# Adding the position codes to token tiles 4 to 15 by accumulating DMA from the gpsimd queue instead of VectorE adds, with new completion semaphores

A Trainium2 kernel in raw Bass, reviewed for correctness before it was run.

## The reference

~~~python
import jax, jax.numpy as jnp
from jax import lax
import numpy as np
D_MODEL = 1024
BATCH = 1
SEQ = 2048
DEPTH = 1
CTX_LEN = 256
GRID_W = 64
EXPAND = 2
MIX_WIDTH = EXPAND * D_MODEL
HGRN_WIDTH = MIX_WIDTH // 2
FOURIER_WIDTH = MIX_WIDTH - HGRN_WIDTH
HGRN_HEAD_DIM = 128
HGRN_HEADS = HGRN_WIDTH // HGRN_HEAD_DIM
FOURIER_GROUPS = 4
FOURIER_GROUP_DIM = FOURIER_WIDTH // FOURIER_GROUPS
IN_WIDTH = 5 * HGRN_WIDTH + 2 * FOURIER_WIDTH
CHUNK = 32
POS_BASE = 10000.0
EPS = 1e-6
F_MIN = 1e-6
kernel_name = "hybrid_hgrn2_fnet_prefix"
F32 = jnp.float32
def rmsnorm(x, w):
    xf = x.astype(F32)
    y = xf * lax.rsqrt(jnp.mean(xf * xf, axis=-1, keepdims=True) + EPS)
    return (y * w.astype(F32)).astype(x.dtype)
def sincos_2d(length, dim):
    rows = length // GRID_W
    row = jnp.repeat(jnp.arange(rows, dtype=F32), GRID_W)
    col = jnp.tile(jnp.arange(GRID_W, dtype=F32), rows)
    quarter = dim // 4
    omega = jnp.power(POS_BASE, -jnp.arange(quarter, dtype=F32) / quarter)
    def axis_code(p):
        ang = p[:, None] * omega[None, :]
        return jnp.concatenate([jnp.sin(ang), jnp.cos(ang)], axis=-1)
    return jnp.concatenate([axis_code(row), axis_code(col)], axis=-1)
def to_heads(t):
    return t.reshape(t.shape[:-1] + (HGRN_HEADS, HGRN_HEAD_DIM))
def split_proj(p):
    a = HGRN_WIDTH
    return jnp.split(p, [a, 2 * a, 3 * a, 4 * a, 5 * a, 5 * a + FOURIER_WIDTH], axis=-1)
def layer_lower_bounds(lower_bounds):
    p = jax.nn.softmax(lower_bounds.astype(F32), axis=1)
    return jnp.cumsum(p, axis=1) - p[:, :1]
def forget_gate(z, lb):
    z = z.astype(F32)
    lb = lb.reshape(HGRN_HEADS, HGRN_HEAD_DIM)
    k = (1.0 - lb) * jax.nn.sigmoid(-z)
    log_f = jnp.log(jnp.maximum(1.0 - k, F_MIN))
    return k, log_f
def chunk_scan(q, k, v, log_f, s0):
    b_, length, h, _ = q.shape
    dv = v.shape[-1]
    n = length // CHUNK
    def blocks(t):
        return t.reshape(b_, n, CHUNK, h, t.shape[-1]).transpose(1, 0, 3, 2, 4)
    tri = jnp.tril(jnp.ones((CHUNK, CHUNK), dtype=bool))[:, :, None]
    def step(state, inp):
        qc, kc, vc, gc = inp
        bcum = jnp.cumsum(gc, axis=2)
        o_inter = jnp.einsum("bhtd,bhde->bhte", qc * jnp.exp(bcum), state)
        rel = jnp.where(tri, bcum[:, :, :, None, :] - bcum[:, :, None, :, :], 0.0)
        decay = jnp.where(tri, jnp.exp(rel), 0.0)
        scores = jnp.einsum("bhtd,bhsd,bhtsd->bhts", qc, kc, decay)
        o_intra = jnp.einsum("bhts,bhse->bhte", scores, vc)
        b_end = bcum[:, :, -1:, :]
        state = state * jnp.exp(b_end)[:, :, 0, :, None] + jnp.einsum(
            "bhsd,bhse->bhde", kc * jnp.exp(b_end - bcum), vc)
        return state, o_inter + o_intra
    s_final, o = lax.scan(step, s0, (blocks(q), blocks(k), blocks(v), blocks(log_f)))
    return o.transpose(1, 0, 3, 2, 4).reshape(b_, length, h, dv), s_final
def final_state(k, v, log_f):
    bcum = jnp.cumsum(log_f, axis=1)
    w = k * jnp.exp(bcum[:, -1:] - bcum)
    return jnp.einsum("bthd,bthe->bhde", w, v)
def fourier_mix(u, w_four, b_four):
    b_, length, _ = u.shape
    ug = u.astype(F32).reshape(b_, length, FOURIER_GROUPS, FOURIER_GROUP_DIM)
    spec = jnp.fft.fftn(ug, axes=(1, 3), norm="ortho").real
    y = jnp.einsum("blgc,gcd->blgd", spec, w_four.astype(F32)).reshape(b_, length, FOURIER_WIDTH)
    return (y + b_four.astype(F32)).astype(u.dtype)
def mix_stream(h, w_in, lb_f, lb_b, s0_f, s0_b, hn_w, w_four, b_four, w_out):
    p = h @ w_in
    i_in, z_f, z_b, q_in, gate_a, u_f, gate_f = split_proj(p)
    v = to_heads(i_in).astype(F32)
    q = jax.nn.silu(to_heads(q_in).astype(F32))
    k_f, g_f = forget_gate(to_heads(z_f), lb_f)
    k_b, g_b = forget_gate(to_heads(z_b), lb_b)
    o_f, s_f = chunk_scan(q, k_f, v, g_f, s0_f)
    flip = lambda t: jnp.flip(t, axis=1)
    o_b, s_b = chunk_scan(flip(q), flip(k_b), flip(v), flip(g_b), s0_b)
    o = o_f + flip(o_b)
    o = o * lax.rsqrt(jnp.mean(o * o, axis=-1, keepdims=True) + EPS)
    o = o * hn_w.astype(F32).reshape(HGRN_HEADS, HGRN_HEAD_DIM)
    y_a = o.reshape(h.shape[:-1] + (HGRN_WIDTH,)).astype(h.dtype) * jax.nn.silu(gate_a)
    y_f = fourier_mix(u_f, w_four, b_four) * jax.nn.silu(gate_f)
    out = jnp.concatenate([y_a, y_f], axis=-1) @ w_out
    return out, s_f, s_b
def context_final_states(h, w_in, lb_f, lb_b):
    p = h @ w_in[:, :3 * HGRN_WIDTH]
    i_in, z_f, z_b = jnp.split(p, [HGRN_WIDTH, 2 * HGRN_WIDTH], axis=-1)
    v = to_heads(i_in).astype(F32)
    k_f, g_f = forget_gate(to_heads(z_f), lb_f)
    k_b, g_b = forget_gate(to_heads(z_b), lb_b)
    flip = lambda t: jnp.flip(t, axis=1)
    return final_state(k_f, v, g_f), final_state(flip(k_b), flip(v), flip(g_b))
def setup_inputs(seed: int = 0) -> dict:
    key = jax.random.key(seed)
    ks = jax.random.split(key, 14)
    d = D_MODEL
    nrm = lambda k, s: jax.random.normal(k, s, dtype=F32)
    return {
        "x": nrm(ks[0], (BATCH, SEQ, d)),
        "c": nrm(ks[1], (BATCH, d)),
        "ctx": nrm(ks[2], (BATCH, CTX_LEN, d)),
        "c_ctx": nrm(ks[3], (d,)),
        "norm_w": 1.0 + 0.02 * nrm(ks[4], (DEPTH, d)),
        "w_ada": 0.5 * d ** -0.5 * nrm(ks[5], (DEPTH, d, 3 * d)),
        "b_ada": 0.01 * nrm(ks[6], (DEPTH, 3 * d)),
        "w_in": d ** -0.5 * nrm(ks[7], (DEPTH, d, IN_WIDTH)),
        "lower_bounds": 1.0 + 0.1 * nrm(ks[8], (2, DEPTH, HGRN_WIDTH)),
        "hgrn_norm_w": 1.0 + 0.02 * nrm(ks[9], (DEPTH, HGRN_WIDTH)),
        "w_fourier": FOURIER_GROUP_DIM ** -0.5 * nrm(ks[10], (DEPTH, FOURIER_GROUPS, FOURIER_GROUP_DIM, FOURIER_GROUP_DIM)),
        "b_fourier": 0.01 * nrm(ks[11], (DEPTH, FOURIER_WIDTH)),
        "w_out": MIX_WIDTH ** -0.5 * nrm(ks[12], (DEPTH, MIX_WIDTH, d)),
        "final_norm_w": 1.0 + 0.02 * nrm(ks[13], (d,)),
    }
def reference(x, c, ctx, c_ctx, norm_w, w_ada, b_ada, w_in, lower_bounds, hgrn_norm_w,
              w_fourier, b_fourier, w_out, final_norm_w):
    b_, length, d = x.shape
    x = x + sincos_2d(length, d).astype(x.dtype)[None]
    lbs = layer_lower_bounds(lower_bounds)
    sc = jax.nn.silu(c)
    scc = jax.nn.silu(c_ctx)
    zero = jnp.zeros((b_, HGRN_HEADS, HGRN_HEAD_DIM, HGRN_HEAD_DIM), dtype=F32)
    for l in range(DEPTH):
        shift, scale, gate = jnp.split(sc @ w_ada[l] + b_ada[l], 3, axis=-1)
        shift_c, scale_c, gate_c = jnp.split(scc @ w_ada[l] + b_ada[l], 3, axis=-1)
        hc = rmsnorm(ctx, norm_w[l]) * (1.0 + scale_c) + shift_c
        if l < DEPTH - 1:
            out_c, s_f, s_b = mix_stream(hc, w_in[l], lbs[0, l], lbs[1, l], zero, zero,
                                         hgrn_norm_w[l], w_fourier[l], b_fourier[l], w_out[l])
        else:
            s_f, s_b = context_final_states(hc, w_in[l], lbs[0, l], lbs[1, l])
        hx = rmsnorm(x, norm_w[l]) * (1.0 + scale[:, None]) + shift[:, None]
        out_x, _, _ = mix_stream(hx, w_in[l], lbs[0, l], lbs[1, l], s_f, s_b,
                                 hgrn_norm_w[l], w_fourier[l], b_fourier[l], w_out[l])
        x = x + gate[:, None] * out_x
        if l < DEPTH - 1:
            ctx = ctx + gate_c * out_c
    return rmsnorm(x, final_norm_w)
_drawn_inputs = setup_inputs
def setup_inputs(seed=0):
    import zlib
    import numpy as np
    out = dict(_drawn_inputs(seed))
    spreads = {}
    factors = {'ctx': 51.148,
     'c_ctx': 64.0,
     'norm_w': 8.0,
     'b_ada': 8.0,
     'hgrn_norm_w': 27.864,
     'b_fourier': 51.017,
     'final_norm_w': 7.815}
    for name, (base, spread) in spreads.items():
        noise = np.random.default_rng([zlib.crc32(name.encode()), seed]).standard_normal(out[name].shape)
        drawn = base * np.exp(spread * noise) if base else spread * noise
        out[name] = __import__('jax').numpy.asarray(drawn.astype(out[name].dtype))
    for name, factor in factors.items():
        out[name] = (out[name] * factor).astype(out[name].dtype)
    return out
~~~

## The kernel before

This version passed the check below.

Parts that the change does not touch are left out, as marked.

~~~python
from contextlib import ExitStack
from dataclasses import dataclass
import concourse.bass as bass
import numpy as np
from concourse import mybir
from concourse.alu_op_type import AluOpType as ALU
F32 = mybir.dt.float32
F32R = mybir.dt.float32r
U8 = mybir.dt.uint8
ACT = mybir.ActivationFunctionType
AX = mybir.AxisListType
P = 128
D = 1024
SEQ = 2048
CTX = 256
GRID_W = 64
KT = D // P
HEADS = 8
HG = HEADS * P
FG = 4
FC = 256
FW = FG * FC
MIX = HG + FW
NT = SEQ // P
GRP = 512
NG = SEQ // GRP
TPG = GRP // P
EPS = 1e-6
F_MIN = 1e-6
COL_I, COL_ZF, COL_ZB, COL_Q, COL_GA, COL_U, COL_GF = (HG * 0, HG, 2 * HG, 3 * HG, 4 * HG, 5 * HG, 5 * HG + FW)
DMA = 16
def mm3(nc, out, st_hi, st_lo, mv_hi, mv_lo, start, stop):
    nc.tensor.matmul(out, st_hi, mv_hi, start=start, stop=False)
    nc.tensor.matmul(out, st_hi, mv_lo, start=False, stop=False)
    return nc.tensor.matmul(out, st_lo, mv_hi, start=False, stop=stop)
def wait_count(engine, sem, n):
    if n > 0:
        engine.wait_ge(sem, n)
def row_on_all(ap_1d, n):
    return ap_1d.rearrange("(o n) -> o n", o=1).to_broadcast([P, n])
class Room:
# ... lines 42 to 52 left out
    def sb(self, name, shape, dt=F32):
        return self.stack.enter_context(self.nc.sbuf_tensor(f"{self.stage}_{name}", shape, dt))
# ... lines 55 to 59 left out
    def ps(self, name, shape=(P, GRP), dt=F32):
        return self.stack.enter_context(self.nc.psum_tensor(f"{self.stage}_{name}", list(shape), dt))
    def sem(self, name):
        s = self.stack.enter_context(self.nc.semaphore(f"{self.stage}_{name}"))
        self.sems.append(s)
        return s
PIECES = {
# ... lines 67 to 72 left out
OF_NEXT = ("query", "key_f", "key_b")
OF_THIS = ("gate_f", "gate_a")
W = 256
H_GROUP = KT * GRP * 4
N_BLOCKS = HG // W
KB = 1024
WORK = 78 * KB
HALF_LINE = 64
@dataclass
class Handover:
# ... lines 83 to 90 left out
    gate_out: object
    product: object
    evacuated: object
    stored: list
    masks_in: object
    mid_here: object
    wave_fills: int
    first_fills: int
    all_fills: int
    keys_stored: int
    queries_stored: int
    all_stored: int
def front(nc, block, r, work, spare, bank, x_rows, ctx_rows, w_ada, w_in, conds, b_ada, b_ada_cols, norm_w_cols, bounds_cols, row_codes, col_code, masks_in,
          ident, masks, one_minus_lb, h_base, h_hi, h_lo, states, value_rows, tokens, waves_even, waves_odd, waves_mid, middle, middle_col, pair_stored, mid_here, pieces, gate_row):
    H = D // 2
    CT = CTX // P
    NB = N_BLOCKS
    HC = KT * CTX * 4
    VALUE_BLOCK = (0, 1, 5, 14)
    BLOCK_V3, BLOCK_F, BLOCK_Q = 6, 12, 13
    HOME = (0, 1, 0, 0, 0, 0, 1, 1, 1, 1, 1, 1, 0, 1, 0)
    def block_c(h):
        return 2 + h if h < 3 else 4 + h
    EVENS, ODDS = 3, 2
    EVEN_N, ODD_N = (HALF + 2) // EVENS, HALF // ODDS
    E_STEPS, STEPS = EVENS * KT, (EVENS + ODDS) * KT
    FILLS = [*((0, f) for f in range(KT + 1)), (1, KT), *((1, f) for f in range(KT)), (2, KT), (2, 0), (3, KT), *((2, f) for f in range(1, KT))]
    WAVE_FILL = len(FILLS)
    FIRST_FILL = WAVE_FILL + (EVENS + ODDS) * FG
    UNITS = 3 * NG
    LAST_FILL = FIRST_FILL + UNITS
    WAVE_STORE = 3 * KT
    FIRST_STORE = WAVE_STORE + (EVENS + ODDS) * FG
    LAST_STORE = FIRST_STORE + UNITS
    WAVE_BANKS = (0, 1, 2, 3, 5, 6, 7)
# ... lines 126 to 131 left out
    T_FILLS = NG * KT
    E_ALL = T_FILLS + KT
    TILES = NT + CT
# ... lines 135 to 142 left out
    TMP = 3
# ... lines 144 to 199 left out
    (cleared, ident_done, consts_set, silu_done, exp_done, lb_done, row_done, rows_copied, vec_done, vec_added, mod_ready, coded, sq_done, root_done,
     inv_done, normed, turned, modulated, split_hi, split_done) = (r.sem(n) for n in (
         "cleared", "ident_done", "consts_set", "silu_done", "exp_done", "lb_done", "row_done", "rows_copied", "vec_done", "vec_added", "mod_ready", "coded",
         "sq_done", "root_done", "inv_done", "normed", "turned", "modulated", "split_hi", "split_done"))
    (hi_done, lo_done, product, evacuated, gate_row_done, gate_added, z_done, sig_done, key_done, gate_raw, scan_done,
# ... lines 205 to 213 left out
    token_here = [r.sem(f"token_here{i}") for i in range(4)]
    ada_view = w_ada[0].rearrange("(k p) n -> p k n", p=P)
    w_view = w_in[0].rearrange("(k p) n -> p k n", p=P)
    token_rows = value_rows.rearrange("(t p) n -> p t n", p=P)
    PAIRS = 2 * KT
    def step_of(s):
        odd = s >= E_STEPS
        j, k = divmod(s - E_STEPS if odd else s, KT)
        return odd, j, k
    def wait_step(engine, s):
        odd, j, k = step_of(s)
        if odd and k == KT - 1:
            engine.wait_ge(product, WAVE_FILL + FG * (EVENS + j + 1))
        else:
            engine.wait_ge(step_done, s + 1 - (j if odd else 0))
    def slot(s):
        odd = s >= E_STEPS
        return token_hi[odd][s % 4], token_raw[odd][s % 4], token_lo[odd][s % 4]
    def loaded_columns(s):
        odd, j, k = step_of(s)
        return ODD_N if odd else min(EVEN_N, HALF - j * EVEN_N)
    @block.gpsimd
    def _(pool):
        pool.memset(ident[:], 0.0).then_inc(cleared, 1)
        pool.wait_ge(cleared, 1)
        pool.affine_select(out=ident[:], in_=ident[:], compare_op=ALU.not_equal, fill=1.0, base=0,
                           pattern=[[-1, P]], channel_multiplier=1).then_inc(ident_done, 1)
        pool.memset(there[:, GRP:GRP + 1], 0.0).then_inc(row_set, 1)
        for i in range(PAIRS):
            at, k = i // KT * GRP, i % KT
            pool.wait_ge(paired, i + 1)
            pool.dma_start(tokens[0][k * P:(k + 1) * P, at:at + GRP], both[i % 2][:]).then_inc(pair_stored[i % 2], DMA)
            pool.dma_start(tokens[1][k * P:(k + 1) * P, at:at + GRP], here[i % 2][:]).then_inc(pair_stored[i % 2], DMA)
        for i in range(2):
            pool.wait_ge(pair_stored[i], PAIRS * DMA)
        pool.wait_ge(mid_stored, EVENS * DMA)
        pool.dma_start(mid_rows[:], waves_mid[0:FG, :]).then_inc(mid_here, DMA)
        pool.dma_start(mid_low_rows[:], waves_mid[FG:2 * FG, :]).then_inc(mid_here, DMA)
        pool.wait_ge(mid_here, 2 * DMA)
        pool.tensor_tensor(mid_rows[:], mid_rows[:], mid_low_rows[:], ALU.add).then_inc(mid_folded, 1)
        pool.wait_ge(mid_folded, 1)
        pool.tensor_tensor(mid_half[:, 0:GRP], mid_rows[:, 0:GRP], mid_rows[:, HALF:GRP:-1], ALU.add)
        pool.tensor_copy(mid_half[:, GRP:GRP + 1], mid_rows[:, GRP:GRP + 1]).then_inc(mid_folded, 1)
        pool.wait_ge(mid_folded, 2)
        pool.tensor_tensor(mid_rows[:, 0:GRP], mid_rows[:, 0:GRP], mid_rows[:, HALF:GRP:-1], ALU.subtract).then_inc(mid_folded, 1)
        pool.wait_ge(mid_folded, 3)
        pool.tensor_tensor(mid_rows[:, GRP:GRP + W], mid_half[:, 0:W], mid_half[:, GRP:W:-1], ALU.add)
        pool.tensor_tensor(mid_rows[:, GRP + W:HALF], mid_half[:, 0:W], mid_half[:, GRP:W:-1], ALU.subtract)
        pool.memset(mid_st[:].bitcast(F32), 0.0).then_inc(mid_cleared, 1)
        pool.wait_ge(mid_ready, 1)
        pool.dma_start(middle[0:FG, :], mid_st[0:FG, :].bitcast(F32)).then_inc(mid_here, DMA)
        pool.dma_start(middle[FG:2 * FG, :], mid_st[2 * MID_AT:2 * MID_AT + FG, :].bitcast(F32)).then_inc(mid_here, DMA)
        pool.dma_start(middle_col, mid_half[:, W:W + 1]).then_inc(mid_here, DMA)
    @block.sync
    def _(sp):
        def load_x(t):
            if t >= NT:
                at = (t - NT) * P
                sp.dma_start(xs[t][:], ctx_rows[at:at + P, :]).then_inc(x_in[t], DMA)
            else:
                at = t * P
                sp.dma_start(xs[t][:], x_rows[at:at + P, :]).then_inc(x_in[t], DMA)
                sp.dma_start(rows[t][:], row_codes[at:at + P, :]).then_inc(x_in[t], DMA)
        def load_mod(k):
            sp.dma_start(w_mod[k][:], w_ada[0][k * P:(k + 1) * P, 0:2 * D]).then_inc(w_mod_in[k], DMA)
        def load_block(at, p):
            wait_count(sp, lo_done, p)
            sp.dma_start(raw[:], w_view[:, :, at:at + W]).then_inc(w_here, DMA)
        def load_forget(h, p):
            wait_count(sp, lo_done, p)
            for d, c in enumerate((COL_ZF, COL_ZB)):
                sp.dma_start(raw[:, :, d * P:(d + 1) * P], w_view[:, :, c + h * P:c + (h + 1) * P]).then_inc(w_here, DMA)
        def load_gate(j):
            at = 2 * D + j * W
            if j in (0, 2):
# ... lines 289 to 292 left out
            wait_count(sp, gate_out, j * DMA)
            sp.dma_start(gate_part[:], b_ada[0:1, at:at + W]).then_inc(gate_bias_in, DMA)
        def store_gate(j):
            sp.wait_ge(gate_added, j + 1)
            sp.dma_start(gate_row[:, j * W:(j + 1) * W], gate_part[:]).then_inc(gate_out, DMA)
        def load_wave_weights(k):
            if k >= 4:
                sp.wait_ge(w_low_done, k - 3)
            sp.dma_start(w_raw[k % 4][:].rearrange("p g c -> p (g c)"), w_in[0][k * P:(k + 1) * P, COL_U:COL_U + FW]).then_inc(w_raw_here[k % 4], DMA)
        def load_tokens(s):
            odd, j, k = step_of(s)
# ... lines 304 to 308 left out
            sp.dma_start(slot(s)[1][:, 0:n], tokens[odd][k * P:(k + 1) * P, at:at + n]).then_inc(token_here[s % 4], DMA)
        sp.dma_start(cond[:], conds).then_inc(cond_in, DMA)
        load_x(0)
        load_mod(0)
        load_x(1)
        load_mod(1)
        load_x(2)
        load_mod(2)
        load_x(3)
        load_mod(3)
        load_block(COL_I, 0)
        for k in range(KT // 2, KT):
            load_mod(k)
        for t in range(4, 8):
            load_x(t)
        for t in range(8, 12):
            sp.wait_ge(coded, t - 3)
            load_x(t)
        for t in range(NT, TILES):
            load_x(t)
        sp.wait_ge(turned, KT)
        for t in range(12, NT):
            sp.wait_ge(coded, t - 3)
            load_x(t)
        load_block(COL_I + W, VALUE_BLOCK[1])
        for h in range(3):
            load_forget(h, block_c(h))
        load_block(COL_I + 2 * W, VALUE_BLOCK[2])
        load_block(COL_I + 3 * W, BLOCK_V3)
        for h in range(3, HEADS):
            load_forget(h, block_c(h))
        for i in range(2):
            sp.wait_ge(pair_stored[i], PAIRS * DMA)
        load_wave_weights(0)
        load_wave_weights(1)
# ... lines 344 to 368 left out
    def _(v):
        def code(t):
            v.wait_ge(x_in[t], 2 * DMA)
            nc.vector.tensor_tensor(xs[t][:, 0:H], xs[t][:, 0:H], rows[t][:], ALU.add)
            nc.vector.tensor_tensor(xs[t][:, H:D], xs[t][:, H:D], col[:], ALU.add).then_inc(coded, 1)
        def norm(t):
            v.wait_ge(root_done, t + 1)
            nc.vector.reciprocal(stat[:, t, 2:3], stat[:, t, 1:2]).then_inc(inv_done, 1)
            v.wait_ge(inv_done, t + 1)
            nc.vector.tensor_scalar(xs[t][:], xs[t][:], stat[:, t, 2:3], None, ALU.mult).then_inc(normed, 1)
        def split_rows(g):
            for k in range(KT):
                e = g * KT + k
                v.wait_ge(modulated, e + 1)
                nc.vector.tensor_copy(h_hi[g][:, k, :], tmp[e % TMP][:]).then_inc(split_hi, 1)
                v.wait_ge(split_hi, e + 1)
                nc.vector.tensor_tensor(h_lo[g][:, k, :], tmp[e % TMP][:], h_hi[g][:, k, :].bitcast(F32),
# ... lines 386 to 402 left out
        def weigh(h):
# ... lines 404 to 409 left out
            v.wait_ge(key_done, m + 1)
            nc.vector.tensor_scalar(gate[:], key[:], -1.0, 1.0, ALU.mult, ALU.add).then_inc(gate_raw, 1)
            v.wait_ge(gate_raw, 2 * m + 1)
            nc.vector.tensor_scalar(gate[:], gate[:], F_MIN, None, ALU.max).then_inc(gate_raw, 1)
# ... lines 414 to 420 left out
        def add_gate_bias(j):
            v.wait_ge(gate_row_done, j + 1)
            v.wait_ge(gate_bias_in, (j + 1) * DMA)
            nc.vector.tensor_tensor(gate_part[:], ps_gate[0:1, 0:W], gate_part[:], ALU.add).then_inc(gate_added, 1)
        def pair_tokens(i):
            b, g, k = i % 2, i // KT, i % KT
            wait_count(v, pair_stored[b], i // 2 * 2 * DMA)
            wait_count(v, paired, i)
            nc.vector.tensor_tensor(here[b][:], h_hi[g][:, k, :].bitcast(F32), h_lo[g][:, k, :].bitcast(F32), ALU.add)
            if g:
                nc.vector.tensor_tensor(there[:, GRP:GRP + 1], h_hi[3][:, k, 0:1].bitcast(F32), h_lo[3][:, k, 0:1].bitcast(F32), ALU.add)
            nc.vector.tensor_tensor(there[:, 0:GRP], h_hi[3 - g][:, k, :].bitcast(F32), h_lo[3 - g][:, k, :].bitcast(F32),
                                    ALU.add).then_inc(summed, 1)
            v.wait_ge(summed, i + 1)
            if i == 0:
# ... lines 436 to 438 left out
        def fold_wave_weights(k):
# ... lines 440 to 448 left out
            nc.vector.tensor_tensor(w_odd[k][:, :, 1:P], left, right, ALU.subtract)
            nc.vector.tensor_tensor(w_fold[k][:, :, 1:P], left, right, ALU.add).then_inc(w_folded, 1)
        def wave_weights_low(k):
            v.wait_ge(w_high_done, k + 1)
# ... lines 453 to 461 left out
        def tokens_low(s):
# ... lines 463 to 466 left out
            if not odd and n < EVEN_N:
                nc.vector.tensor_copy(high[:, n:EVEN_N], h_hi[2][:, k, 0:EVEN_N - n])
                nc.vector.tensor_copy(low[:, n:EVEN_N], h_lo[2][:, k, 0:EVEN_N - n])
            nc.vector.tensor_tensor(low[:, 0:n], whole[:, 0:n], high[:, 0:n].bitcast(F32), ALU.subtract).then_inc(token_low_done, 1)
        nc.vector.memset(silu_wide[:], 0.0).then_inc(wide_cleared, 1)
# ... lines 472 to 481 left out
        v.wait_ge(lb_done, 4)
        nc.vector.tensor_scalar(one_minus_lb[:], lb_inv[:], -1.0, 1.0, ALU.mult, ALU.add).then_inc(lb_done, 1)
        v.wait_ge(lb_done, 5)
        v.wait_ge(consts_set, 2)
        v.wait_ge(col_in, P // GRID_W * DMA)
        code(0)
        for t in range(1, 4):
            code(t)
            norm(t - 1)
        norm(3)
        split_block(VALUE_BLOCK[0], 1)
        v.wait_ge(vec_done, 1)
        nc.vector.tensor_tensor(vec[:].rearrange("p (i c) s -> p i c s", i=TPG), ps_vec,
                                bias[:].rearrange("p (i c o) -> p i c o", i=TPG, o=1).to_broadcast([P, TPG, TPG, 2]), ALU.add).then_inc(vec_added, 1)
        v.wait_ge(vec_added, 1)
        nc.vector.tensor_copy(mod_add[:], vec[:, 0:KT, :])
        nc.vector.scalar_tensor_tensor(mod_mul[:], vec[:, KT:2 * KT, :], 1.0,
                                       nw[:].rearrange("p (n o) -> p n o", o=1).to_broadcast([P, KT, 2]),
                                       ALU.add, ALU.mult).then_inc(mod_ready, 1)
        split_rows(0)
        code(4)
        for t in range(5, 8):
            code(t)
            norm(t - 1)
        code(8)
        norm(7)
        split_rows(1)
        for t in range(9, 12):
            code(t)
            norm(t - 1)
        code(12)
        norm(11)
        split_rows(2)
        for t in range(13, NT):
            code(t)
            norm(t - 1)
        norm(NT - 1)
        for t in range(NT, TILES):
            norm(t)
        split_rows(3)
        split_context()
        v.wait_ge(split_done, E_ALL)
        split_block(VALUE_BLOCK[1], 2)
        v.wait_ge(product, fill_of(0, KT) + 1)
        split_block(block_c(0), 4)
        pair_tokens(0)
        pair_tokens(1)
        v.wait_ge(z_done, 1)
        split_block(block_c(1), 6)
# ... lines 531 to 574 left out
        split_block(BLOCK_Q, 23, P)
        add_gate_bias(0)
        add_gate_bias(1)
        mid_rows_low()
        v.wait_ge(product, FIRST_FILL + 2 * NG)
        split_block(VALUE_BLOCK[3], 26)
        add_gate_bias(2)
        add_gate_bias(3)
    @block.scalar
    def _(act):
        def root(t):
            if t < NT:
                act.wait_ge(coded, t + 1)
            else:
                act.wait_ge(x_in[t], DMA)
            wait_count(act, sq_done, t)
            nc.scalar.activation(junk[:], xs[t][:], ACT.Square, accum_out=stat[:, t, 0:1]).then_inc(sq_done, 1)
            act.wait_ge(sq_done, t + 1)
            nc.scalar.activation(stat[:, t, 1:2], stat[:, t, 0:1], ACT.Sqrt, scale=1.0 / D, bias=eps[:, 0:1]).then_inc(root_done, 1)
        def copy_rows():
            act.wait_ge(row_done, 1)
            nc.scalar.activation(rows_sc[:], bank[1][:], ACT.Copy).then_inc(rows_copied, 1)
        def modulate_rows(g):
            for k in range(KT):
                e = g * KT + k
# ... lines 600 to 680 left out
        def leave_state(h):
# ... lines 682 to 686 left out
            for d in range(2):
                act.dma_start(states[d][h * P:(h + 1) * P, :], state[:, d, :]).then_inc(s_out, DMA)
        act.dma_start(bias[:], b_ada_cols[:, 0:2 * KT]).then_inc(small_in, DMA)
        act.dma_start(nw[:], norm_w_cols).then_inc(small_in, DMA)
        act.dma_start(lb_in[:], bounds_cols).then_inc(small_in, DMA)
        for half in range(P // GRID_W):
            act.dma_start(col[half * GRID_W:(half + 1) * GRID_W, :], col_code).then_inc(col_in, DMA)
        act.dma_start(masks[:], masks_in).then_inc(masks_in_sem, DMA)
        act.wait_ge(cond_in, DMA)
        nc.scalar.activation(silu[:], cond[:], ACT.Silu).then_inc(silu_done, 1)
# ... lines 697 to 993 left out
BASE = 8
MID = BASE // 2
LEVELS = (BASE, 16, 32, 64)
MASKED = 3
def score_masks():
    s, t = np.arange(P)[:, None], np.arange(P)[None, :]
    masks = np.zeros((P, 2, MASKED, P), np.uint8)
# ... lines 1001 to 1023 left out
def heads(nc, block, r, front_room, work, spare, bank, handed, w_in, one_minus_lb, ident, masks, h_hi, h_lo, states, value_rows, scratch, o_rows):
    PROD, OPS, GATED, CHAIN, TOT = 8, 6, 7, 5, 5
    KEYS_T, INC, OUT = 6, 7, 8
    BANK_OF = (1, 2, 2, 2)
    PARTS = [slice(at, at + 32) for at in range(0, P, 32)]
    PIECE_SLOT = (0, 1, 0, 1, 0)
    PIECES_OF = [[(name, h + 1) for name in OF_NEXT] + [(name, h) for name in OF_THIS] for h in range(HEADS - 2)]
    PIECES_OF += [[(name, HEADS - 1) for name in OF_NEXT] + [("gate_f", HEADS - 2)],
                  [("gate_a", HEADS - 2)] + [(name, HEADS - 1) for name in OF_THIS]]
    EIGHT = (0, 1, 3, 4, 5, 7, 8, 9)
    SLOTS_OF = [[tuple(range(10))] * NG] * (HEADS - 2) + [[EIGHT] * NG, [EIGHT] * (NG - 1) + [()]]
    FIRST_PIECE = [sum(map(len, PIECES_OF[:h])) for h in range(HEADS + 1)]
    FIRST_UNIT = [NG * n for n in FIRST_PIECE]
    HC, VALUES, QUERY_W, RAW, GATE_W, OUT_ROWS, LITTLE = (work + i * KB for i in (60, 44, 28, 0, 8, 24, 76))
# ... lines 1038 to 1081 left out
    LOADS = 3
# ... lines 1083 to 1103 left out
    def next_step(h, g):
        return (h, g + 1) if g < NG - 1 else (h + 1, 0)
    def tile(ap, t):
        return ap[:, t * P:(t + 1) * P]
    def outputs(pe, h, g):
        n, b = NG * h + g, g % 2
        for d in range(2):
            wait_count(pe, copied[d], MASKED * n + MASKED)
            wait_count(pe, chained[d], CHAIN * n + TPG)
            for t in range(TPG):
                before = t if d == 0 else TPG - 1 - t
# ... lines 1115 to 1132 left out
    def chain(v, h, g):
        n = NG * h + g
        for j in range(TPG):
            for d in range(2):
# ... lines 1137 to 1141 left out
                nc.vector.scalar_tensor_tensor(state[d][:, j + 1, :], state[d][:, j, :], total_of(d, P)[:, j:j + 1],
                                               ps[d][1][:, t, :], ALU.mult, ALU.add).then_inc(chained[d], 1)
    @block.gpsimd
    def _(pool):
# ... lines 1146 to 1169 left out
    def _(sp):
        def start_state(h):
            for d in range(2):
                wait_count(sp, chained[d], CHAIN * NG * h)
                sp.dma_start(state[d][:, TPG, :], states[d][bass.ds(h * P, P), :]).then_inc(start_here[d], DMA)
        def load(h, g, parts=("key", "value", "query")):
            for d in range(2):
# ... lines 1177 to 1358 left out
    def _(v):
# ... lines 1360 to 1374 left out
        def join_scores(h, g):
            n = NG * h + g
            for d in range(2):
                whole = score[group_of(d, g)]
                v.wait_ge(copied[d], MASKED * n + 1)
                v.wait_ge(copied[1 - d], MASKED * (NG * h + NG - 1 - g) + MASKED)
                nc.vector.tensor_tensor(whole[:], whole[:], near[d][:], ALU.add).then_inc(joined[d], 1)
        def copy_scores(d, g, c, bank):
            into = near[d] if c == 0 and g >= NG // 2 else score[group_of(d, g)]
# ... lines 1384 to 1387 left out
        def prepare(h, g, part):
            n, b = NG * h + g, g % 2
            for d in range(2):
# ... lines 1391 to 1394 left out
                elif part == 1:
                    wait_count(v, gated[d], GATED * n + 1)
                    nc.vector.tensor_scalar(gate[d][:], key[d][b][:], -1.0, 1.0, ALU.mult, ALU.add).then_inc(gated[d], 1)
                elif part == 2:
                    wait_count(v, gated[d], GATED * n + 2)
# ... lines 1400 to 1423 left out
        def step(h, g, last):
            n, b = NG * h + g, g % 2
            ends = last and g == NG - 1
            if g < NG // 2:
                if n == 0:
                    v.wait_ge(handed.mid_here, 5 * DMA)
                clear_scores(h, g)
            for d in range(2):
# ... lines 1432 to 1439 left out
            if n == 0:
                v.wait_ge(score_cleared, 2)
                v.wait_ge(handed.masks_in, DMA)
            for d in range(2):
                if g < NG // 2:
# ... lines 1445 to 1481 left out
            for d in range(2):
# ... lines 1483 to 1485 left out
                wait_count(v, product[d], PROD * n + 1)
                nc.vector.tensor_copy(state[d][:, 0, :], state[d][:, TPG, :]).then_inc(chained[d], 1)
            if not ends:
                chain(v, h, g)
# ... lines 1490 to 1511 left out
HALF, QUART = SEQ // 2, SEQ // 4
TAIL_ROOM = 207 * KB + 256
SPARE = 12 * KB
MID_AT = 32
MID_K = 2 * MID_AT + FG
QT = QUART // P
# ... lines 1518 to 1537 left out
def tail(nc, block, r, heads_room, base, bank, left, ident, tables_in, chan_in, sign_cols_in, sign_row_in, w_fourier, b_cols_in, waves_even, waves_odd, middle, middle_col, gate_f, gate_a, y_f,
         x_rows, row_codes, col_code, w_out, o_rows, gate_row, hgrn_cols_in, final_norm_w, out_rows):
    CC = FC // P
    H = D // 2
    F_FIRST = 6
    FOLD, SMALL_W, TAB = 0, 64 * KB + HALF_LINE, 80 * KB + 2 * HALF_LINE
    PARTS, ROWS, LITTLE = 144 * KB + 2 * HALF_LINE, 176 * KB + 3 * HALF_LINE, 204 * KB + 3 * HALF_LINE
    TAB_PLACE = (0, 2, 1, 3)
    def at(name, shape, offset, dt=F32):
        return r.at(name, shape, base + offset, dt)
    TIMES = (QT // 2, QT, QT // 2, QT)
# ... lines 1549 to 1581 left out
    F_SETS = (SMALL_W, SMALL_W + 8 * KB, ROWS)
# ... lines 1583 to 1586 left out
    A_PLACE = (PARTS + 24 * KB, F_SETS[1])
# ... lines 1588 to 1627 left out
    LATE = (left.w_here, *w_here, *f_here, f_hi_done, f_lo_done, f_used, *o_here, *x_here, *out_stored, summed, squared, reduced, rooted, inverted, scaled,
# ... lines 1629 to 1632 left out
    W_ORDER = [*range(KT, 2 * KT), 0, 1, 4, 5, 2, 3, 6, 7]
    A_ORDER = (0, 2, 1, 3)
    TABLE_AT = (0, QT, QT // 2, 2 * QT)
    EIGHTH = QUART // 2
    M_LAST = 2 * FG - 1
# ... lines 1638 to 1644 left out
    F_SPLITS = [*((t, 0, F_FIRST) for t in range(3)), *((t, F_FIRST, KT) for t in range(3)), *((t, 0, KT) for t in range(3, NT))]
# ... lines 1646 to 1676 left out
    def _(sp):
# ... lines 1678 to 1706 left out
        def load_x(t):
            tok, b = slice(t * P, (t + 1) * P), t % 2
            sp.dma_start(x[b][:], x_rows[tok, :]).then_inc(x_here[b], DMA)
            wait_count(sp, coded, t)
            sp.dma_start(row[:], row_codes[tok, :]).then_inc(x_here[b], DMA)
        sp.wait_ge(left.proj_done, left.all_units)
        load_w(0)
# ... lines 1714 to 1716 left out
        for i in range(3):
            part = middle[i // 2 * FG:(i // 2 + 1) * FG, :]
            sp.dma_start(mid_st[i * MID_AT:i * MID_AT + FG, :].bitcast(F32), part).then_inc(mid_here, DMA)
        sp.dma_start(mid_col[:], middle_col).then_inc(mid_here, DMA)
        load_table(0)
        load_table(2)
# ... lines 1723 to 1764 left out
        for half in range(P // GRID_W):
            sp.dma_start(col[half * GRID_W:(half + 1) * GRID_W, :], col_code).then_inc(rows_here, DMA)
        sp.wait_ge(f_used, 1)
        load_f(6)
# ... lines 1769 to 1783 left out
    def _(v):
        def fold_again(n, a):
# ... lines 1786 to 1798 left out
            if a == 2:
# ... lines 1800 to 1804 left out
                nc.vector.tensor_tensor(out[:, EIGHTH + 1:QUART], half[:, 1:EIGHTH], half[:, QUART - 1:EIGHTH:-1],
                                        ALU.add).then_inc(fold_done, 1)
                return
            nc.vector.tensor_tensor(out, src[:, 0:QUART], src[:, HALF:QUART:-1], op).then_inc(fold_done, 1)
# ... lines 1809 to 1832 left out
        def combine(n, c, odd):
# ... lines 1834 to 1838 left out
            if odd:
                nc.vector.tensor_tensor(y[:, 1:HALF:2], cos[:], sin, ALU.subtract)
                nc.vector.tensor_tensor(y[:, SEQ - 1:HALF:-2], cos[:], sin, ALU.add).then_inc(combined, 1)
            else:
                below = y[:, 0:HALF].rearrange("p (m two s) -> p two m s", two=2, s=2)[:, :, :, 0]
                nc.vector.tensor_tensor(below, cos[:].rearrange("p (two m) -> p two m", two=2),
                                        sin.rearrange("p (two m) -> p two m", two=2), ALU.subtract)
                nc.vector.tensor_tensor(y[:, SEQ - 2:HALF:-4], cos[:, EIGHTH:], sin[:, EIGHTH:], ALU.add)
                nc.vector.tensor_tensor(y[:, SEQ - 4:HALF:-4], cos[:, 1:EIGHTH], sin[:, 1:EIGHTH], ALU.add).then_inc(combined, 1)
        def gate_y(n, c):
            m = 2 * n + c
            v.wait_ge(combined, 2 * m + 2)
            v.wait_ge(top_copied, m + 1)
            v.wait_ge(g_here[c], (n + 1) * DMA)
            nc.vector.scalar_tensor_tensor(g[c][:], y[:], b_cols[:, m:m + 1], g[c][:], ALU.add, ALU.mult).then_inc(y_gated, 1)
        def split_w_low(j):
            k = W_ORDER[j]
# ... lines 1856 to 1867 left out
        def add_directions(t):
            b = t % 2
            v.wait_ge(o_here[b], (t // 2 + 1) * 3 * DMA)
            nc.vector.tensor_tensor(o[0][b][:], o[0][b][:], o[1][b][:], ALU.add).then_inc(summed, 1)
        def reduce_squares(t):
            v.wait_ge(squared, t + 1)
            wait_count(v, inverted, t)
            nc.vector.tensor_reduce(stat[:, 0, :], by_head(work[:]), AX.X, ALU.add).then_inc(reduced, 1)
        def scale_heads(t):
            oo = o[0][t % 2]
# ... lines 1878 to 1894 left out
        def add_codes(t):
            b = t % 2
            v.wait_ge(x_here[b], (t // 2 + 1) * 2 * DMA)
            nc.vector.tensor_tensor(x[b][:, 0:H], x[b][:, 0:H], row[:], ALU.add)
            nc.vector.tensor_tensor(x[b][:, H:D], x[b][:, H:D], col[:], ALU.add).then_inc(coded, 1)
        def add_residual(t):
            b = t % 2
# ... lines 1902 to 1906 left out
            last.then_inc(products_used, 1)
            v.wait_ge(coded, t + 1)
            v.wait_ge(products_used, t + 1)
            nc.vector.tensor_tensor(x[b][:], x[b][:], tmp[:], ALU.add).then_inc(residual, 1)
        def finish(t):
            b = t % 2
# ... lines 1913 to 2008 left out
    def _(act):
# ... lines 2010 to 2082 left out
        act.wait_ge(small_here, len(small) * DMA)
        nc.scalar.activation(sign_cols[:], raw_sign[:], ACT.Copy).then_inc(signs_ready, 1)
        nc.scalar.activation(sign_row[:], raw_sign_row[:], ACT.Copy).then_inc(signs_ready, 1)
        for n in range(FG):
            last = n == FG - 1
# ... lines 2088 to 2160 left out
    def _(pe):
# ... lines 2162 to 2178 left out
        def middle(n):
            pe.wait_ge(cw_copied, 2 * n + 2)
            pe.wait_ge(mid_here, 4 * DMA)
            pe.wait_ge(cw_lo_done, 2 * n + 2)
            pe.wait_ge(fold_done, 5 * n + 1)
# ... lines 2184 to 2296 left out
        f_part(1, F_FIRST, KT)
        for t in range(NT):
            a_part(t, 0)
            if t + 1 < NT:
                turn_heads(t + 1)
            a_part(t, 1)
            if t == 0:
                f_part(2, F_FIRST, KT)
            elif t + 2 < NT:
                f_part(t + 2, 0, KT)
    return LATE
def program(nc, x, ctx, w_ada, b_ada, w_in, w_fourier, w_out, final_norm_w, conds, b_ada_cols, norm_w_cols, bounds_cols,
            hgrn_cols, b_fourier_cols, row_codes, col_code, masks_in, tables, chan_tables, sign_cols, sign_row, out):
    def scratch(name, shape):
        return nc.dram_tensor(name, shape, F32).ap()
    gate_row = scratch("residual_gate", (1, D))
    states = [scratch(f"context_state{d}", (HG, P)) for d in range(2)]
    value_rows = scratch("value_rows", (SEQ, HG))
    middle, middle_col = scratch("middle", (2 * FG, HALF)), scratch("middle_col", (FG, 1))
    tokens = [scratch(f"token_{name}", (D, HALF)) for name in ("sums", "differences")]
    waves_even, waves_odd, waves_mid = scratch("waves_even", (FG * P, HALF + 2)), scratch("waves_odd", (FG * P, HALF)), scratch("waves_mid", (2 * FG, HALF + 2))
    o_rows = [scratch(f"head_out{d}", (SEQ, HG)) for d in range(2)]
    pieces = {name: scratch(f"piece_{name}", (HG, SEQ)) for name in PIECES}
    y_f = scratch("fourier_out", (FW, SEQ))
    with Room(nc, "all") as r, Room(nc, "head") as heads_room:
        ident = r.sb("ident", [P, P])
        r.sb("lead", [P, HALF_LINE], U8)
        base = r.slab("room", TAIL_ROOM)
        spare = r.slab("spare", SPARE)
        pair_stored = [r.sem(f"pair_stored{i}") for i in range(2)]
        mid_here = r.sem("mid_here")
        bank = [r.ps(f"bank{i}") for i in range(8)]
        work = base + 128 * KB + 3 * HALF_LINE
        with Room(nc, "hidden") as s:
            masks = s.at("masks", [P, 2, MASKED, P], work + WORK, U8)
            one_minus_lb = s.at("one_minus_lb", [P, 2, HEADS], work + WORK + 2 * MASKED * P)
            h_hi = [s.at(f"h_hi{g}", [P, KT, GRP], base + g * H_GROUP, F32R) for g in range(NG)]
            h_lo = [s.at(f"h_lo{g}", [P, KT, GRP], base + (NG + g) * H_GROUP, F32R) for g in range(NG)]
        with nc.Block() as block:
            with Room(nc, "front") as front_room:
                handed = front(nc, block, front_room, work, spare, bank, x[0], ctx[0], w_ada, w_in, conds, b_ada, b_ada_cols, norm_w_cols,
                               bounds_cols, row_codes, col_code, masks_in, ident, masks, one_minus_lb, base, h_hi, h_lo, states,
                               value_rows, tokens, waves_even, waves_odd, waves_mid, middle, middle_col, pair_stored,
                               mid_here, pieces, gate_row)
                left = heads(nc, block, heads_room, front_room, work, spare, bank, handed, w_in, one_minus_lb, ident, masks, h_hi, h_lo,
                             states, value_rows, pieces, o_rows)
            with Room(nc, "tail") as tail_room:
                late = tail(nc, block, tail_room, heads_room, base, bank, left, ident, tables, chan_tables, sign_cols, sign_row,
                            w_fourier[0].rearrange("g c d -> (g c) d"), b_fourier_cols, waves_even, waves_odd, middle, middle_col,
                            pieces["gate_f"], pieces["gate_a"], y_f, x[0], row_codes, col_code, w_out, o_rows, gate_row, hgrn_cols, final_norm_w, out[0])
        with nc.Block() as block:
            @block.gpsimd
            def _(pool):
                for sem in (*late, *pair_stored, mid_here):
                    pool.sem_clear(sem)
def as_columns(v):
    return np.ascontiguousarray(np.asarray(v).reshape(-1, P).T)
def position_codes():
    quarter = D // 4
    omega = np.power(np.float32(10000.0), -np.arange(quarter, dtype=np.float32) / np.float32(quarter))
    def code(n):
        angle = (np.arange(n, dtype=np.float32)[:, None] * omega[None, :]).astype(np.float64)
        return np.concatenate([np.sin(angle), np.cos(angle)], axis=-1).astype(np.float32)
    return code(SEQ // GRID_W), code(GRID_W)
AS_GIVEN = ["x", "ctx", "w_ada", "b_ada", "w_in", "w_fourier", "w_out", "final_norm_w"]
def kernel(**inputs):
    import concourse.bacc as bacc
    from concourse.bass_utils import run_bass_kernel_spmd
    nc = bacc.Bacc("TRN2", target_bir_lowering=False, num_devices=1, dynamic_dma_scratch_size=4 * KB)
    row_code, col_code = position_codes()
    tables, chan_tables, sign_cols, sign_row = wave_tables()
    given = {name: inputs[name] for name in AS_GIVEN}
    given |= {
        "conds": np.stack([as_columns(inputs["c"]), as_columns(inputs["c_ctx"])], axis=-1),
        "b_ada_cols": as_columns(inputs["b_ada"]),
        "norm_w_cols": as_columns(inputs["norm_w"]),
        "bounds_cols": as_columns(inputs["lower_bounds"]).reshape(P, 2, HEADS),
        "hgrn_cols": as_columns(inputs["hgrn_norm_w"]),
        "b_fourier_cols": as_columns(inputs["b_fourier"]),
        "row_codes": np.repeat(row_code, GRID_W, axis=0), "col_code": col_code, "masks": score_masks(),
        "tables": tables, "chan_tables": chan_tables, "sign_cols": sign_cols, "sign_row": sign_row,
    }
    arrays, args = {}, []
    for name, a in given.items():
        a = np.ascontiguousarray(a)
        arrays[f"in_{name}"] = a
        args.append(nc.dram_tensor(f"in_{name}", a.shape, mybir.dt.from_np(a.dtype), kind="ExternalInput").ap())
    args.append(nc.dram_tensor("out", (1, SEQ, D), F32, kind="ExternalOutput").ap())
    program(nc, *args)
    return run_bass_kernel_spmd(nc, [arrays], core_ids=[0]).results[0]["out"]
~~~

## The change

The change takes the position-code additions for twelve of the sixteen token tiles off VectorE. A full-width code table becomes an input. Once a tile of x has landed, gpsimd adds its codes in place with an accumulating DMA, and ScalarE waits on that DMA before taking the row's squares. SP no longer loads row codes for those tiles and no longer throttles its x loads on `coded`, so tiles arrive earlier and VectorE only normalises and splits.

~~~diff
--- before.py
+++ after.py
@@ -99,9 +99,9 @@
     all_fills: int
     keys_stored: int
     queries_stored: int
     all_stored: int
-def front(nc, block, r, work, spare, bank, x_rows, ctx_rows, w_ada, w_in, conds, b_ada, b_ada_cols, norm_w_cols, bounds_cols, row_codes, col_code, masks_in,
+def front(nc, block, r, work, spare, bank, x_rows, ctx_rows, w_ada, w_in, conds, b_ada, b_ada_cols, norm_w_cols, bounds_cols, row_codes, col_code, codes, code_in, masks_in,
           ident, masks, one_minus_lb, h_base, h_hi, h_lo, states, value_rows, tokens, waves_even, waves_odd, waves_mid, middle, middle_col, pair_stored, mid_here, pieces, gate_row):
     H = D // 2
     CT = CTX // P
     NB = N_BLOCKS
@@ -231,15 +231,23 @@
         return token_hi[odd][s % 4], token_raw[odd][s % 4], token_lo[odd][s % 4]
     def loaded_columns(s):
         odd, j, k = step_of(s)
         return ODD_N if odd else min(EVEN_N, HALF - j * EVEN_N)
+    def wait_coded(engine, t):
+        if t < TPG:
+            engine.wait_ge(coded, t + 1)
+        else:
+            engine.wait_ge(code_in[t % TPG], t // TPG * DMA)
     @block.gpsimd
     def _(pool):
         pool.memset(ident[:], 0.0).then_inc(cleared, 1)
         pool.wait_ge(cleared, 1)
         pool.affine_select(out=ident[:], in_=ident[:], compare_op=ALU.not_equal, fill=1.0, base=0,
                            pattern=[[-1, P]], channel_multiplier=1).then_inc(ident_done, 1)
         pool.memset(there[:, GRP:GRP + 1], 0.0).then_inc(row_set, 1)
+        for t in range(TPG, NT):
+            pool.wait_ge(x_in[t], DMA)
+            pool.dma_start(xs[t][:], codes[t * P:(t + 1) * P, :], accum_op=ALU.add).then_inc(code_in[t % TPG], DMA)
         for i in range(PAIRS):
             at, k = i // KT * GRP, i % KT
             pool.wait_ge(paired, i + 1)
             pool.dma_start(tokens[0][k * P:(k + 1) * P, at:at + GRP], both[i % 2][:]).then_inc(pair_stored[i % 2], DMA)
@@ -272,9 +280,10 @@
                 sp.dma_start(xs[t][:], ctx_rows[at:at + P, :]).then_inc(x_in[t], DMA)
             else:
                 at = t * P
                 sp.dma_start(xs[t][:], x_rows[at:at + P, :]).then_inc(x_in[t], DMA)
-                sp.dma_start(rows[t][:], row_codes[at:at + P, :]).then_inc(x_in[t], DMA)
+                if t < TPG:
+                    sp.dma_start(rows[t][:], row_codes[at:at + P, :]).then_inc(x_in[t], DMA)
         def load_mod(k):
             sp.dma_start(w_mod[k][:], w_ada[0][k * P:(k + 1) * P, 0:2 * D]).then_inc(w_mod_in[k], DMA)
         def load_block(at, p):
             wait_count(sp, lo_done, p)
@@ -321,15 +330,13 @@
             load_mod(k)
         for t in range(4, 8):
             load_x(t)
         for t in range(8, 12):
-            sp.wait_ge(coded, t - 3)
             load_x(t)
         for t in range(NT, TILES):
             load_x(t)
         sp.wait_ge(turned, KT)
         for t in range(12, NT):
-            sp.wait_ge(coded, t - 3)
             load_x(t)
         load_block(COL_I + W, VALUE_BLOCK[1])
         for h in range(3):
             load_forget(h, block_c(h))
@@ -498,25 +505,16 @@
         nc.vector.scalar_tensor_tensor(mod_mul[:], vec[:, KT:2 * KT, :], 1.0,
                                        nw[:].rearrange("p (n o) -> p n o", o=1).to_broadcast([P, KT, 2]),
                                        ALU.add, ALU.mult).then_inc(mod_ready, 1)
         split_rows(0)
-        code(4)
-        for t in range(5, 8):
-            code(t)
-            norm(t - 1)
-        code(8)
-        norm(7)
+        for t in range(4, 8):
+            norm(t)
         split_rows(1)
-        for t in range(9, 12):
-            code(t)
-            norm(t - 1)
-        code(12)
-        norm(11)
+        for t in range(8, 12):
+            norm(t)
         split_rows(2)
-        for t in range(13, NT):
-            code(t)
-            norm(t - 1)
-        norm(NT - 1)
+        for t in range(12, NT):
+            norm(t)
         for t in range(NT, TILES):
             norm(t)
         split_rows(3)
         split_context()
@@ -583,9 +581,9 @@
     @block.scalar
     def _(act):
         def root(t):
             if t < NT:
-                act.wait_ge(coded, t + 1)
+                wait_coded(act, t)
             else:
                 act.wait_ge(x_in[t], DMA)
             wait_count(act, sq_done, t)
             nc.scalar.activation(junk[:], xs[t][:], ACT.Square, accum_out=stat[:, t, 0:1]).then_inc(sq_done, 1)
@@ -2305,9 +2303,9 @@
             elif t + 2 < NT:
                 f_part(t + 2, 0, KT)
     return LATE
 def program(nc, x, ctx, w_ada, b_ada, w_in, w_fourier, w_out, final_norm_w, conds, b_ada_cols, norm_w_cols, bounds_cols,
-            hgrn_cols, b_fourier_cols, row_codes, col_code, masks_in, tables, chan_tables, sign_cols, sign_row, out):
+            hgrn_cols, b_fourier_cols, row_codes, col_code, codes, masks_in, tables, chan_tables, sign_cols, sign_row, out):
     def scratch(name, shape):
         return nc.dram_tensor(name, shape, F32).ap()
     gate_row = scratch("residual_gate", (1, D))
     states = [scratch(f"context_state{d}", (HG, P)) for d in range(2)]
@@ -2324,8 +2322,9 @@
         base = r.slab("room", TAIL_ROOM)
         spare = r.slab("spare", SPARE)
         pair_stored = [r.sem(f"pair_stored{i}") for i in range(2)]
         mid_here = r.sem("mid_here")
+        code_in = [r.sem(f"code_in{i}") for i in range(TPG)]
         bank = [r.ps(f"bank{i}") for i in range(8)]
         work = base + 128 * KB + 3 * HALF_LINE
         with Room(nc, "hidden") as s:
             masks = s.at("masks", [P, 2, MASKED, P], work + WORK, U8)
@@ -2334,9 +2333,9 @@
             h_lo = [s.at(f"h_lo{g}", [P, KT, GRP], base + (NG + g) * H_GROUP, F32R) for g in range(NG)]
         with nc.Block() as block:
             with Room(nc, "front") as front_room:
                 handed = front(nc, block, front_room, work, spare, bank, x[0], ctx[0], w_ada, w_in, conds, b_ada, b_ada_cols, norm_w_cols,
-                               bounds_cols, row_codes, col_code, masks_in, ident, masks, one_minus_lb, base, h_hi, h_lo, states,
+                               bounds_cols, row_codes, col_code, codes, code_in, masks_in, ident, masks, one_minus_lb, base, h_hi, h_lo, states,
                                value_rows, tokens, waves_even, waves_odd, waves_mid, middle, middle_col, pair_stored,
                                mid_here, pieces, gate_row)
                 left = heads(nc, block, heads_room, front_room, work, spare, bank, handed, w_in, one_minus_lb, ident, masks, h_hi, h_lo,
                              states, value_rows, pieces, o_rows)
@@ -2346,9 +2345,9 @@
                             pieces["gate_f"], pieces["gate_a"], y_f, x[0], row_codes, col_code, w_out, o_rows, gate_row, hgrn_cols, final_norm_w, out[0])
         with nc.Block() as block:
             @block.gpsimd
             def _(pool):
-                for sem in (*late, *pair_stored, mid_here):
+                for sem in (*late, *pair_stored, *code_in, mid_here):
                     pool.sem_clear(sem)
 def as_columns(v):
     return np.ascontiguousarray(np.asarray(v).reshape(-1, P).T)
 def position_codes():
@@ -2372,9 +2371,10 @@
         "norm_w_cols": as_columns(inputs["norm_w"]),
         "bounds_cols": as_columns(inputs["lower_bounds"]).reshape(P, 2, HEADS),
         "hgrn_cols": as_columns(inputs["hgrn_norm_w"]),
         "b_fourier_cols": as_columns(inputs["b_fourier"]),
-        "row_codes": np.repeat(row_code, GRID_W, axis=0), "col_code": col_code, "masks": score_masks(),
+        "row_codes": np.repeat(row_code, GRID_W, axis=0), "col_code": col_code,
+        "codes": np.concatenate([np.repeat(row_code, GRID_W, axis=0), np.tile(col_code, (SEQ // GRID_W, 1))], axis=1), "masks": score_masks(),
         "tables": tables, "chan_tables": chan_tables, "sign_cols": sign_cols, "sign_row": sign_row,
     }
     arrays, args = {}, []
     for name, a in given.items():
~~~

## The check

The check is the build for the chip, then a run in the instruction-level simulator with its race detector on. The run must end, and the outputs must be finite and agree with the reference within bounds. The ways it can end:

A. it passes
B. a data race: two accesses to the same memory (SBUF, PSUM or DRAM) that nothing orders, a PSUM bank conflict among them
C. a semaphore race: a wait that different increments can meet, or an increment or clear that is not ordered with a wait and can change what the wait sees
D. deadlock or hang: instructions wait on each other for ever, whether the build finds the cycle, the simulator stops, or the run times out
E. NaN or inf turns up in an output or on the way
F. wrong values: finite, but they differ from the reference by more than the check allows
G. a read of memory that was never written or still holds another tile's data, or an access out of bounds
H. the build refuses the kernel: no space, an operand or instruction that the hardware rules do not allow, or a check of the builder such as low-precision accumulation
I. the chip stops the program with an error

## The review, before the run

**Code values and arguments: safe.** `codes` joins `np.repeat(row_code, GRID_W, axis=0)` (2048 by 512) to `np.tile(col_code, (SEQ // GRID_W, 1))` (2048 by 512). This is the layout the two VectorE adds produced, with the same single fp32 add per element. The key sits between `col_code` and `masks` in `given` and in `program`, and the call to `front` follows its signature.

**DMA kind: safe.** The accumulate is issued from gpsimd, which the Trainium skill's DMA page ("DMA: Bandwidth & Descriptors") requires. Source and destination are both [128, 1024] fp32, so there is no cast.

**x load before accumulate: safe.** For `t >= TPG` only one DMA raises `x_in[t]`, and `pool.wait_ge(x_in[t], DMA)` waits for all 16. The old fixed count of `2 * DMA` for every tile implies that `x_in` has one semaphore per tile. `code(t)` still waits for `2 * DMA`, but is now called only for tiles 0 to 3, which still load two.

**Progress: safe in the visible code.** SP issues x4 to x11 with no wait. It then waits for `turned >= KT`, which depends on group 0 alone. Gpsimd blocks on x12 to x15 before its pair loop, but `paired` rises only after `split_rows(3)`. `coded` now stops at 4, and `wait_coded` uses it only for `t < TPG`. A hidden wait on a larger `coded` would hang, but no shown line has one.

**xs reuse: probably safe.** Loads of xs[12..15] keep `sp.wait_ge(turned, KT)`. The removed `coded` waits look like protection for reused `rows` slots, and those loads are gone. The placement of xs[8..11] is hidden. The old wait also placed those loads after `split_rows(0)`, so an overlap with `w_mod` or early `rows` would now be exposed.

**`code_in`: the least trusted place.** There are four semaphores for twelve DMAs. `code_in[0]` is raised by t = 4, 8 and 12. ScalarE waits for `t // TPG * DMA`, which is 16, 32 and 48. The totals are right, but the wait for 16 identifies tile 4 only if tile 8's accumulate cannot post before tile 4's has finished.

Several places could supply that order:
- The gpsimd loop waits only for `x_in[t]` and then issues. It never waits for `code_in[t % TPG]` before issuing the DMA for t + 4.
- SP used to hold x8 behind `sp.wait_ge(coded, t - 3)`, which is 5 at t = 8, so tile 4 had been coded. The diff deletes that line, and x8 now loads straight after x7.
- For t = 12, `turned >= KT` concerns tiles 0 to 3 and says nothing about the accumulate for tile 8.
- Sharing the gpsimd queue does not help. The skill's DMA page says that completion is not FIFO per issuer, and that two in-flight DMAs on one semaphore can let a wait pass early, because the later one's engine completions fill the count.

So `engine.wait_ge(code_in[0], 16)` can be met by, say, 10 increments from tile 4 and 6 from tile 8. The Square could then read xs[4] while codes are still landing. The wait for 32 has the same fault against t = 12, and so do the other three semaphores.

The rest of the kernel avoids this pattern. `x_in` has one semaphore per tile, `w_mod_in` is indexed per k, and `w_raw_here[k % 4]` is reused only after `w_low_done`. `pair_stored` is reused only after VectorE has waited for it. Twelve semaphores, or a gpsimd wait for `code_in[t % TPG]` at `(t // TPG - 1) * DMA` before each issue from t = 8, would close the gap.

**Clears: safe.** `code_in` is cleared in the final block, after ScalarE has waited for 48 on each.

**Space:** there are no new SBUF buffers. Four more semaphores probably fit.

Chances: A 19%, B 10%, C 61%, D 3%, E 1%, F 2%, G 1%, H 3%, I 0%.

Forecast: C.

## The result

The version failed with a semaphore race.

~~~text
SemaphoreRace: Activation (I-1311) waits for semaphore $103 all_code_in0 >= 16, which can be met by Pool (I-206) (incremented it to 16) and also by Pool (I-214) (incremented it to 32): on hardware the wait may pass after either.
~~~

## The repair

A later version passed the same check. Against the failing version:

~~~diff
--- before.py
+++ after.py
@@ -230,29 +230,29 @@
         odd = s >= E_STEPS
         return token_hi[odd][s % 4], token_raw[odd][s % 4], token_lo[odd][s % 4]
     def loaded_columns(s):
         odd, j, k = step_of(s)
         return ODD_N if odd else min(EVEN_N, HALF - j * EVEN_N)
     def wait_coded(engine, t):
         if t < TPG:
             engine.wait_ge(coded, t + 1)
         else:
-            engine.wait_ge(code_in[t % TPG], t // TPG * DMA)
+            engine.wait_ge(code_in[t - TPG], DMA)
     @block.gpsimd
     def _(pool):
         pool.memset(ident[:], 0.0).then_inc(cleared, 1)
         pool.wait_ge(cleared, 1)
         pool.affine_select(out=ident[:], in_=ident[:], compare_op=ALU.not_equal, fill=1.0, base=0,
                            pattern=[[-1, P]], channel_multiplier=1).then_inc(ident_done, 1)
         pool.memset(there[:, GRP:GRP + 1], 0.0).then_inc(row_set, 1)
         for t in range(TPG, NT):
             pool.wait_ge(x_in[t], DMA)
-            pool.dma_start(xs[t][:], codes[t * P:(t + 1) * P, :], accum_op=ALU.add).then_inc(code_in[t % TPG], DMA)
+            pool.dma_start(xs[t][:], codes[t * P:(t + 1) * P, :], accum_op=ALU.add).then_inc(code_in[t - TPG], DMA)
         for i in range(PAIRS):
             at, k = i // KT * GRP, i % KT
             pool.wait_ge(paired, i + 1)
             pool.dma_start(tokens[0][k * P:(k + 1) * P, at:at + GRP], both[i % 2][:]).then_inc(pair_stored[i % 2], DMA)
             pool.dma_start(tokens[1][k * P:(k + 1) * P, at:at + GRP], here[i % 2][:]).then_inc(pair_stored[i % 2], DMA)
         for i in range(2):
             pool.wait_ge(pair_stored[i], PAIRS * DMA)
         pool.wait_ge(mid_stored, EVENS * DMA)
         pool.dma_start(mid_rows[:], waves_mid[0:FG, :]).then_inc(mid_here, DMA)
@@ -2317,19 +2317,19 @@
     pieces = {name: scratch(f"piece_{name}", (HG, SEQ)) for name in PIECES}
     y_f = scratch("fourier_out", (FW, SEQ))
     with Room(nc, "all") as r, Room(nc, "head") as heads_room:
         ident = r.sb("ident", [P, P])
         r.sb("lead", [P, HALF_LINE], U8)
         base = r.slab("room", TAIL_ROOM)
         spare = r.slab("spare", SPARE)
         pair_stored = [r.sem(f"pair_stored{i}") for i in range(2)]
         mid_here = r.sem("mid_here")
-        code_in = [r.sem(f"code_in{i}") for i in range(TPG)]
+        code_in = [r.sem(f"code_in{i}") for i in range(NT - TPG)]
         bank = [r.ps(f"bank{i}") for i in range(8)]
         work = base + 128 * KB + 3 * HALF_LINE
         with Room(nc, "hidden") as s:
             masks = s.at("masks", [P, 2, MASKED, P], work + WORK, U8)
             one_minus_lb = s.at("one_minus_lb", [P, 2, HEADS], work + WORK + 2 * MASKED * P)
             h_hi = [s.at(f"h_hi{g}", [P, KT, GRP], base + g * H_GROUP, F32R) for g in range(NG)]
             h_lo = [s.at(f"h_lo{g}", [P, KT, GRP], base + (NG + g) * H_GROUP, F32R) for g in range(NG)]
         with nc.Block() as block:
             with Room(nc, "front") as front_room:
~~~

## Which parts matter

Each of these was run through the same check:

- only the part of the repair at lines 239 to 239 (from `engine.wait_ge(code_in[t % TPG], t // TPG * DMA)`) of the failing version: was refused by the build ("IndexError: list index out of range /   line 581, in front: @block.scalar /   line 711, in _: root(t)")
- only the part of the repair at lines 249 to 249 (from `pool.dma_start(xs[t][:], codes[t * P:(t + 1) * P, :], accum_op=ALU.add`) of the failing version: was refused by the build ("IndexError: list index out of range /   line 2385, in kernel: program(nc, *args) /   line 2336, in program: handed = front(nc, block, front_room, work, spare, bank, x[0], ctx[0], w_ada, w_in, conds, b_ada, b_ada_cols, norm_w_cols,")
- only the part of the repair at lines 2326 to 2326 (from `code_in = [r.sem(f"code_in{i}") for i in range(TPG)]`) of the failing version: failed with a semaphore race, as before
- the repair without its part at lines 239 to 239 (from `engine.wait_ge(code_in[t % TPG], t // TPG * DMA)`) of the failing version: deadlocked ("DeadlockException: Deadlock detected! / simulate(): machine quiescent with 52 timeline(s) still parked — deadlock: /   core 0 I-1365: parked on SemWait { wait: SyncWait { sync_type: semaphore, id: 103, ant_name: Some("all_code_in0"), wait_mode: sem_ge_imm, wait_value: Some(32), wait_reg: None }, receive_overhead_ns: 4 }")
- the repair without its part at lines 249 to 249 (from `pool.dma_start(xs[t][:], codes[t * P:(t + 1) * P, :], accum_op=ALU.add`) of the failing version: failed with a semaphore race, as before
- the repair without its part at lines 2326 to 2326 (from `code_in = [r.sem(f"code_in{i}") for i in range(TPG)]`) of the failing version: was refused by the build ("IndexError: list index out of range /   line 2385, in kernel: program(nc, *args) /   line 2336, in program: handed = front(nc, block, front_room, work, spare, bank, x[0], ctx[0], w_ada, w_in, conds, b_ada, b_ada_cols, norm_w_cols,")

## Why

**The fault.** Twelve accumulating DMAs share four semaphores. The gpsimd loop over `range(TPG, NT)` ends each trip with `.then_inc(code_in[t % TPG], DMA)`, so `code_in[0]` is raised by t = 4, 8 and 12. ScalarE waits in `wait_coded` with `engine.wait_ge(code_in[t % TPG], t // TPG * DMA)`. On `code_in[0]` that is 16, 32 and 48.

The totals agree, but nothing keeps ScalarE's wait for 16 ahead of the next increment. Before each accumulate, gpsimd waits only for `x_in[t]`. It does not wait for the earlier accumulate on that semaphore, nor for ScalarE to have consumed it. SP loads tile 8 directly after tile 7.

**The message.** It names `all_code_in0 >= 16`. On that semaphore only t = 4 gives that threshold. The increment to 16 (I-206) is the first on the semaphore, t = 4. The increment to 32 (I-214) is the second, t = 8. A wait and a DMA per trip over four trips account for the eight instruction numbers between them. The checker finds that the wait may pass after either.

**Why the old line was no remedy.** The removed `sp.wait_ge(coded, t - 3)` used to hold tile 8's load until `coded` reached 5. In the visible changed code `coded` stops at 4, so restoring the line would leave that wait unmet (not run). The repair does not restore it.

**The repair.** It makes `NT - TPG` = 12 semaphores, raises `code_in[t - TPG]`, and waits for `DMA` on that same index. Each semaphore then has one increment, of 16, and a wait for all of it. This cures the fault: the wait identifies its own DMA even with several in flight. Nothing is merely hidden from the checker.

The runs show that all three edits are needed:

- **Only the list made longer:** the race remains, since indices 4 to 11 go unused.
- **Repair without the increment edit:** the race remains. Three DMAs still raise `code_in[0]` while the wait for t = 4 asks it for 16.
- **Repair without the wait edit:** deadlock. In gpsimd's order `code_in[0]` is raised once, at t = 4, and stays at 16. Later in ScalarE's order, the wait for t = 8 asks it for 32. The report shows I-1365 parked on `wait_value: Some(32)` for `all_code_in0`. This is a count that is never reached, not a cycle.
- **Only the wait edit, only the increment edit, or the repair without the longer list:** `IndexError`. The index `t - TPG` reaches 4 at t = 8, and the list has four entries.

The code table, its layout, the accumulate itself, the dropped row loads and the dropped SP waits are unchanged in the version that passed. None of them had to be undone to cure the failure.

**Not settled.** The printed message covers only the wait for 16 on `code_in[0]`. The other three semaphores, and the wait for 32 against t = 12, follow the same pattern by reading, but no printed report names them.

## On a chip

Yes, it could do harm. The Trainium skill's DMA page says that when two DMAs in flight share a semaphore, early engine completions of the later one can fill the count, and it reports stale data seen that way on trn2. ScalarE could then square xs[4] with codes still landing and release VectorE's in-place multiply into the same accumulate; no run on a chip is shown for this kernel.

## The review in hindsight

The review forecast C, and the tool named the semaphore and threshold it had worked out. The deciding step was to list the trips that raise one semaphore, "`code_in[0]` is raised by t = 4, 8 and 12", and then check each possible source of order between the DMA for t = 4 and the one for t = 8. The first remedy it offered, twelve semaphores, is the repair that passed.

The second remedy is not shown to satisfy the check. The review said that a gpsimd wait for `code_in[t % TPG]` before each issue "would close the gap". Such a wait makes tile 4's data land before tile 8's increment begins, which answers the partial-count danger. It does not put ScalarE's wait for 16 ahead of the increment to 32. Whether the checker would accept it was not run. `pair_stored`, which the review cited among the sound uses, does more: VectorE waits on it and then, as far as the printed lines show, lets gpsimd go on through `paired`, so the consumer's wait precedes the next increment.

## What to carry to other kernels

When work moves onto DMAs that share semaphores in rotation, list the trips that raise each semaphore. For every intermediate wait, find the line that makes the issuer of the next DMA on that semaphore wait for the earlier ones, or for the waiter to have passed; matching totals are not enough. If a change removes a throttle on the producer, check whether that throttle was supplying this order. Here one semaphore per DMA cured the fault, and the list, the increment and the wait had to change together: every partial version run here failed.
